# A change to a kernel

A Trainium2 kernel in raw Bass. Each change is traced through the code before it is run; then its result is given, and at the end why.

## The inputs

From the reference program:

~~~python
D_MODEL = 1024
BATCH = 1
SEQ = 256
DEPTH = 2
DEC_BATCH = 1
DEC_SEQ = 512
PAST_LEN = 128
A_HEADS = 4
A_QK_DIM = 64
A_V_DIM = 2 * A_QK_DIM
B_HEADS = 4
B_K_DIM = 64
B_V_DIM = 128
B_GATE_RANK = 16
B_GATE_NORM = 16.0
B_CHUNK = 64
C_HEADS = 4
C_QK_DIM = 128
C_V_DIM = 256
C_CHUNK = 64
C_FGATE_BIAS_LO = 3.0
C_FGATE_BIAS_HI = 6.0
D_FF = 256 * (-(-8 * D_MODEL // (3 * 256)))
Q_BLOCK = 128
EPS = 1e-6
N_EVEN = (DEPTH + 1) // 2
N_ODD = DEPTH // 2
EVEN_IN_SIZES = (A_HEADS * 2 * A_QK_DIM, A_HEADS * 2 * A_QK_DIM, A_HEADS * A_V_DIM,
                 B_HEADS * B_K_DIM, B_HEADS * B_K_DIM, B_HEADS * B_V_DIM, B_HEADS * B_V_DIM, 2 * B_GATE_RANK)
EVEN_IN = sum(EVEN_IN_SIZES)
EVEN_MIX = A_HEADS * A_V_DIM + B_HEADS * B_V_DIM
ODD_IN_SIZES = (C_HEADS * C_QK_DIM, C_HEADS * C_QK_DIM, C_HEADS * C_V_DIM, C_HEADS * C_V_DIM, 4 * C_HEADS)
ODD_IN = sum(ODD_IN_SIZES)
ODD_MIX = C_HEADS * C_V_DIM
kernel_name = 'hybrid_diffattn_gla_mlstm_encoder'
~~~

The reference program's inputs, by name, type and shape:

~~~text
x_prompt: float32 [1, 256, 1024]
x_sample: float32 [1, 512, 1024]
c_prompt: float32 [1, 1024]
c_sample: float32 [1, 1024]
w_mod: float32 [2, 1024, 6144]
b_mod: float32 [2, 6144]
norm1_g: float32 [2, 1024]
norm2_g: float32 [2, 1024]
even_w_in: float32 [1, 1024, 3104]
even_lam_q1: float32 [1, 64]
even_lam_k1: float32 [1, 64]
even_lam_q2: float32 [1, 64]
even_lam_k2: float32 [1, 64]
even_attn_sub_g: float32 [1, 128]
even_gk_w_f: float32 [1, 16, 256]
even_gk_b_f: float32 [1, 256]
even_gk_w_b: float32 [1, 16, 256]
even_gk_b_b: float32 [1, 256]
even_gla_norm_g: float32 [1, 512]
even_w_out: float32 [1, 1024, 1024]
odd_w_in: float32 [1, 1024, 3088]
odd_gate_b: float32 [1, 16]
odd_norm_g: float32 [1, 1024]
odd_w_out: float32 [1, 1024, 1024]
ffn_w_gu: float32 [2, 1024, 5632]
ffn_w_down: float32 [2, 2816, 1024]
final_g: float32 [1024]
~~~

## The kernel

This version passes the check below. Parts that the changes do not touch are left out, as marked.

~~~python
from contextlib import ExitStack, contextmanager
import concourse.bass as bass
from concourse import mybir
F32 = mybir.dt.float32
F32R = mybir.dt.float32r
I32 = mybir.dt.int32
I8 = mybir.dt.int8
BF16 = mybir.dt.bfloat16
ACT = mybir.ActivationFunctionType
ALU = mybir.AluOpType
AX = mybir.AxisListType
P = 128
D = 1024
KD = D // P
DEPTH = 2
SEQS = ((0, 256), (256, 512))
T = 768
TILES = T // P
SEQ_TILES = ((0, 2), (2, 4))
SEQ_OF_TILE = (0, 0, 1, 1, 1, 1)
EPS = 1e-6
# ... lines 22 to 25 left out
FG_FIRST = (0, 8, 16)
UNIT = 256
SLOT = KD * P
SLOTS = 4
A_HEADS, A_QK, A_V = 4, 64, 128
B_HEADS, B_K, B_V, B_RANK, B_NORM, CHUNK = 4, 64, 128, 16, 16.0, 64
C_HEADS, C_QK, C_V = 4, 128, 256
# ... lines 33 to 35 left out
MODT = 6 * KD
Y_PAIRS = (2, 3, 1, 0)
MOD_FIRST = 2 * D
MOD_BLOCK = 512
MOD_KS = 2
MOD_PARTS = KD // MOD_KS
SH1, SC1, G1, SH2, SC2, G2 = (i * KD for i in range(6))
FLOAT_MAX = 3.4028234663852886e38
NARROW_E, NARROW_O = 2 * B_RANK, 4 * C_HEADS
# ... lines 45 to 50 left out
        self.kind, self.slots, self.ks, self.at = kind, slots, ks, at
        self.raw = {"lowrank0": SLOTS, "gates1": SLOTS + 1}.get(name, at % SLOTS)
def plan_units():
    units, at = [], 0
    def add(name, numbers, kind, ks=KD):
# ... lines 56 to 77 left out
def build(nc, w, outs):
    units = plan_units()
    phase = {}
# ... lines 81 to 83 left out
    with ctx:
        cursor = [(nc.sbuf_base + 31) // 32 * 32]
        def at(name, offset, shape, dt=F32):
            return nc.alloc_sbuf_tensor_at(name, shape, dt, offset=offset)
# ... lines 88 to 97 left out
        ROW = T * 4
        KB = 1024
# ... lines 100 to 102 left out
        R = region(SLOTS * SLOT * 4)
        W = region(SLOTS * SLOT * 4)
        raw = at("raw", R, [P, SLOTS * SLOT])
        w_lo = at("w_lo", R, [P, SLOTS * SLOT], F32R)
        w_hi = at("w_hi", W, [P, SLOTS * SLOT], F32R)
        LEAD = 16
        H = region(2 * KD * (ROW + 4 * LEAD))
        hs_hi = at("hs_hi", H, [P, KD, LEAD + T], F32R)
        hs_lo = at("hs_lo", H + KD * (ROW + 4 * LEAD), [P, KD, LEAD + T], F32R)
        h_hi, h_lo = hs_hi[:, :, LEAD:LEAD + T], hs_lo[:, :, LEAD:LEAD + T]
        Z = region(90 * KB)
# ... lines 114 to 118 left out
        x_rows = at("x_rows", Z + 24 * KB, [P, TILES, D])
        square = [at(f"square{b}", Z + (2 * GT + b) * ROW, [P, T]) for b in range(2)]
        square_sum = at("square_sum", Z + (2 * GT + 2) * ROW, [P, T])
        rstd_diag = at("rstd_diag", Z + 57 * KB, [P, TILES, P])
        normed = [at(f"normed{b}", Z + 76 * KB + b * ROW, [P, T]) for b in range(2)]
# ... lines 124 to 130 left out
        late_acc = [at(f"late_acc{b}", Z + (68 + 4 * b) * KB, [P, 2, MOD_BLOCK]) for b in range(2)]
        turned_acc = at("turned_acc", Z + 86 * KB, [P, 2 * MOD_BLOCK])
        block_sums = own("block_sums", [P, 2, 2, MOD_BLOCK // 32])
        fold = own("fold", [P, P])
        ident = own("ident", [P, P])
        ones = own("ones", [P, P])
        b_cols = own("b_cols", [P, DEPTH * MODT])
# ... lines 138 to 144 stand in the diff
        dummy = own("dummy", [P, 1])
        G = region(2048)
        gk_w = at("gk_w", G, [2 * B_RANK, 2, B_HEADS * B_K])
        gate_b = own("gate_b", [P, 1])
        GR = 32 + C_HEADS
        f_row = at("f_row", F, [GR, T])
# ... lines 151 to 153 left out
        sum_sq = own("sum_sq", [P, 24])
        in_range = own("in_range", [P, 24])
        rstd = own("rstd", [P, 24])
        gates_lo = own("gates_lo", [P, KD, 4, C_HEADS])
# ... lines 158 to 212 left out
        def tri_len(d, i):
            first, n = SEQ_TILES[SEQ_OF_TILE[i]]
# ... lines 215 to 223 left out
        junk_o = at("junk_o", small + 64, [P, C_V])
        z_co = at("z_co", small + 64 + 4 * C_V, [P, C_HEADS, TILES, C_V])
# ... lines 226 to 233 stand in the diff
        def pair(g):
            return bank[2 * g][:, 0:256], bank[2 * g + 1][:, 0:512]
        def wide_pair(g):
            return bank[2 * g][:, 0:258], bank[2 * g + 1][:, 0:512]
        def wide_seq(ap, s):
            return ap[:, LEAD - 2:LEAD + 256] if s == 0 else ap[:, LEAD + 256:LEAD + T]
        NORM_AT = {1: (0, 1), 2: (1, 0), 3: (1, 1)}
        def seq(ap, s):
            return ap[:, SEQS[s][0]:SEQS[s][0] + SEQS[s][1]]
        def sem(name):
            return ctx.enter_context(nc.semaphore(name))
        raw_loaded = [sem(f"raw_loaded{b}") for b in range(SLOTS + 2)]
        wide_loaded = [sem(f"wide_loaded{k}") for k in range(KD)]
        mod_loaded = [sem(f"mod_loaded{b}") for b in range(2)]
        row_taken = sem("row_taken")
        fold_ready = sem("fold_ready")
        sums_ready = sem("sums_ready")
        hi_ready = sem("hi_ready")
        unit_split = sem("unit_split")
        mod_full = sem("mod_full")
        mod_ready = sem("mod_ready")
        group_full = sem("group_full")
        free_act = sem("free_act")
        free_dve = sem("free_dve")
# ... lines 258 to 264 stand in the diff
        c_ready = sem("c_ready")
        dve_step = sem("dve_step")
        acc_step = [sem(f"acc_step{s}") for s in range(2)]
        act_step = sem("act_step")
        sq_ready = sem("sq_ready")
        sq_summed = sem("sq_summed")
        mean_full = sem("mean_full")
        mean_ready = sem("mean_ready")
        root_ready = sem("root_ready")
        rdiag_ready = sem("rdiag_ready")
        rstd_full = sem("rstd_full")
        normed_ready = sem("normed_ready")
        h_hi_ready = sem("h_hi_ready")
        h_ready = sem("h_ready")
# ... lines 279 to 289 left out
        tr_free = sem("tr_free")
        y_scaled = sem("y_scaled")
        root_inverse = sem("root_inverse")
# ... lines 293 to 343 left out
        rows_zero = sem("rows_zero")
# ... lines 345 to 407 left out
        def seq_chunks(s):
            first, n = SEQS[s][0] // CHUNK, SEQS[s][1] // CHUNK
            return first, n
        STATE_GROUPS = []
        for step in range(SEQS[1][1] // CHUNK - 1):
            for d in range(2):
                group = []
                for p in range(2):
                    for s in range(2):
                        first, n = seq_chunks(s)
# ... lines 418 to 427 left out
        def slot_of(tile, u):
            if u.kind == "narrow":
                return narrow[u.name][0 if tile is raw else 1 if tile is w_hi else 2][:]
            return tile[:, u.raw * SLOT:u.raw * SLOT + u.slots * SLOT]
        def unit_parts(u):
            r, hi, lo = slot_of(raw, u), slot_of(w_hi, u), slot_of(w_lo, u)
            if u.name.startswith("gates"):
                r = r[:, 0:KD * NARROW_O].rearrange("p (k a h) -> p k a h", k=KD, a=4)
                hi, lo = (wt.rearrange("p (k a h) -> p k a h", k=KD, a=4)[:, :, :, 0:C_HEADS] for wt in (hi, lo))
                return r, hi, lo
            n = KD * NARROW_E if u.name.startswith("lowrank") else u.ks * P * u.slots
            return r[:, 0:n], hi[:, 0:n], lo[:, 0:n]
# ... lines 440 to 447 left out
        def mod_column(l, c):
            return bank[7][:, (l * MODT + c) * 2:(l * MODT + c) * 2 + 2]
# ... lines 450 to 456 stand in the diff
        mods_at, sums_at, done_at = {}, {}, {}
        EARLY = 6 * MOD_PARTS
        spread = []
        for name, n, count in (("bqk0", 0, 2), ("bqk0", 1, 3), ("bqk0", 2, 2), ("bqk0", 3, 3), ("lowrank0", 0, 2),
# ... lines 461 to 476 left out
        N_EARLY = EARLY // MOD_PARTS
# ... lines 478 to 531 left out
        assert sum(c for (i, _), c in steps_at.items()) - even_steps == len(ODD_PLAN)
        def rows(weight):
            return weight.rearrange("(k p) c -> p k c", p=P)
        block = ctx.enter_context(nc.Block())
        @block.sync
        def _(sp):
            sp.dma_start(c_rows[0:8, :], w["c_prompt"].rearrange("l (c p) -> (l c) p", p=P)).then_inc(c_loaded, 16)
            sp.dma_start(c_rows[8:16, :], w["c_sample"].rearrange("l (c p) -> (l c) p", p=P)).then_inc(c_loaded, 16)
            def load(u, parts):
                if u.prior is not None:
                    sp.wait_ge(group_full, units[u.prior].g1)
                for dst, src in parts:
                    sp.dma_start(dst, src).then_inc(raw_loaded[u.raw], 16)
            def columns(name, src, first, width=None, only=None):
                for u in phase[name] if only is None else (only,):
                    c = width or u.slots * P
                    half = u.ks // 2
                    dst = slot_of(raw, u)[:, 0:u.ks * c].rearrange("p (k c) -> p k c", k=u.ks)
                    load(u, [(dst[:, k:k + half, :], src[:, k:k + half, first + u.n * c:first + (u.n + 1) * c])
                             for k in (0, half)])
            def gu(l, g):
                src = rows(w["ffn_w_gu"][l])
                for u in phase[f"gu{l}{g}"]:
                    c = u.n % 2 * FF + (FG_FIRST[g] + u.n // 2) * P
                    dst = slot_of(raw, u).rearrange("p (k c) -> p k c", k=KD)
                    load(u, [(dst[:, k:k + KD // 2, :], src[:, k:k + KD // 2, c:c + P]) for k in (0, KD // 2)])
            def down(l, g):
                ks = FG_TILES[g]
                src = rows(w["ffn_w_down"][l, FG_FIRST[g] * P:(FG_FIRST[g] + ks) * P, :])
# ... lines 561 to 574 stand in the diff
                    columns(f"ak{l}", src, 512)
                    columns(f"bg{l}", src, 2560)
                    columns(f"av{l}", src, 1024)
                    columns(f"outb{l}", rows(w["even_w_out"][l // 2][D // 2:, :]), 0)
                    columns(f"outa{l}", rows(w["even_w_out"][l // 2][:D // 2, :]), 0)
                else:
                    src = rows(w["odd_w_in"][l // 2])
# ... lines 582 to 590 left out
            for t in range(TILES):
                sp.wait_ge(y_ready, t + 1)
                s = SEQ_OF_TILE[t]
                r = (t - SEQ_TILES[s][0]) * P
                sp.dma_start(outs[s][0, r:r + P, :], y_rows[:, t, :]).then_inc(stored, 16)
            sp.wait_ge(stored, 16 * TILES)
        @block.gpsimd
        def _(pool):
            nc.gpsimd.memset(ident[:], 0.0).then_inc(pool_made, 1)
            nc.gpsimd.memset(ones[:], 1.0).then_inc(pool_made, 1)
            pool.wait_ge(pool_made, 1)
            nc.gpsimd.affine_select(out=ident[:], in_=ident[:], compare_op=ALU.not_equal, fill=1.0, base=0,
                                    pattern=[[-1, P]], channel_multiplier=1).then_inc(pool_made, 1)
            nc.gpsimd.memset(gk_w[:], 0.0).then_inc(pool_made, 1)
# ... lines 605 to 648 left out
            def mod_loads(first, stop):
                for m in range(first, stop):
# ... lines 651 to 655 left out
                    src = rows(w["w_mod"][l])[:, part * MOD_KS:(part + 1) * MOD_KS, c:c + MOD_BLOCK]
                    pool.dma_start(mod_raw(m)[:], src).then_inc(mod_loaded[m % 2], 16)
            pool.wait_ge(mod_full, KD)
# ... lines 659 to 663 left out
            pool.wait_ge(mod_full, KD + 1 + len(MOD_BLOCKS))
            pool.wait_ge(x_spilled, 32)
            pool.wait_ge(h_ready, BEFORE_ODD + ALL_NORMED)
            nc.gpsimd.memset(narrow["gates1"][1][:].bitcast(F32), 0.0).then_inc(rows_zero, 1)
            for row in (i_row, lf_row, m_row):
                nc.gpsimd.memset(row[:], 0.0).then_inc(rows_zero, 1)
            nc.gpsimd.memset(z_cv[:, :, :, C_V:C_V + 1].rearrange("p h t o -> p (h t o)"), 1.0).then_inc(rows_zero, 1)
# ... lines 671 to 675 left out
        def _(pe):
            mm = nc.tensor.matmul
# ... lines 678 to 680 left out
                for by, count in u.before[m]:
                    pe.wait_ge(free[by], count)
# ... lines 683 to 694 stand in the diff
                for s in range(2):
                    pe.wait_ge(acc_step[s], KD * (b + 1))
                pe.wait_ge(mod_ready, b + 1)
                if b >= N_EARLY:
                    pe.wait_ge(fold_ready, 5)
                    pe.wait_ge(sums_ready, b - N_EARLY + 1)
                    mm(fold_bank(b), fold[:], block_sums[:, b % 2, :, :].rearrange("p s c -> p (s c)"), start=True, stop=True
                       ).then_inc(mod_full, 1)
                    return
                for m in range(MOD_BLOCK // P):
                    for s in range(2):
# ... lines 706 to 720 stand in the diff
                last.then_inc(mean_full, 1)
            def norm_rows(n):
                for t in range(TILES):
# ... lines 724 to 730 stand in the diff
                return last
            def normal(o, k):
                return (h_hi, h_lo)[o][:, k, :]
            def gated(o, k):
                return (act_hi, act_lo)[o][:, k, :]
            def turned(first):
# ... lines 737 to 743 left out
            def feature_tile(u, operand, before=None, mix=None):
                pe.wait_ge(unit_split, u.i + 1)
# ... lines 746 to 758 left out
            def two_feature_tiles(us, operand, before, mix=None):
                for u in us:
                    pe.wait_ge(unit_split, u.i + 1)
# ... lines 762 to 857 left out
            def mix_even():
# ... lines 859 to 911 left out
                def b_values(it):
# ... lines 913 to 918 left out
                    rows = slice((h % 2) * B_K, (h % 2 + 1) * B_K)
# ... lines 920 to 947 left out
                def a_scores(it):
# ... lines 949 to 953 left out
                    for c in range(2):
                        rows = slice(c * A_QK, (c + 1) * A_QK)
# ... lines 956 to 966 left out
                def a_values(it):
                    t, h = ATT_ITERS[it]
                    s = SEQ_OF_TILE[t]
                    first, nb = SEQ_TILES[s]
# ... lines 971 to 995 left out
            def mix_odd():
# ... lines 997 to 1012 left out
                def values(n, t):
# ... lines 1014 to 1021 left out
                    first, nt = SEQ_TILES[SEQ_OF_TILE[t]]
# ... lines 1023 to 1029 left out
                for step in ODD_PLAN:
# ... lines 1031 to 1049 left out
                    elif step[0] == "turn":
# ... lines 1051 to 1054 left out
                        for m in range(2):
                            turn_tile(pair(2 + m), lambda t: h_o[:, h, t, m * P:(m + 1) * P]).then_inc(mix_full, 1)
# ... lines 1057 to 1065 left out
            pe.wait_ge(pool_made, 3)
            pe.wait_ge(c_loaded, 32)
            transpose(bank[3][:, 0:16], c_rows[:], ident[0:16, 0:16]).then_inc(cols_full, 1)
            pe.wait_ge(c_ready, 1)
            pe.wait_ge(lam_row, 1)
            mm(bank[2][:, 0:1], ones[0:1, :], lam_s[0:1, 3:4], start=True, stop=True)
# ... lines 1072 to 1089 stand in the diff
            token_units(phase["bv0"], mix)
            feature_units("aq0", mix=mix)
# ... lines 1092 to 1100 left out
            feature_units("cq1", norm=2)
            narrow_unit("gates1", P)
            feature_units("ck1", mix=mix)
            token_units(odd_units, mix)
            feature_units("out1", lambda k: pe.wait_ge(mix_lo, KD + k + 1), turned_odd, mix)
# ... lines 1106 to 1112 stand in the diff
                if t >= 4:
                    pe.wait_ge(y_ready, t - 3)
# ... lines 1115 to 1121 left out
        def _(act):
            fn = nc.scalar.activation
            steps = [0]
            def link(ins):
                steps[0] += 1
                ins.then_inc(act_step, 1)
                act.wait_ge(act_step, steps[0])
            splits = [0]
            def split_to(i):
                while splits[0] < len(units):
# ... lines 1132 to 1137 stand in the diff
                        act.wait_ge(rows_zero, 1)
                    fn(hi, r, ACT.Copy).then_inc(hi_ready, 1)
                    splits[0] += 1
            def mix_steps(u, slot, mix):
                if mix is not None:
                    for _ in range(steps_at.get((u.i, slot), 0)):
                        next(mix)
            def run(us, take, mix=None):
                for u in us:
                    split_to(u.i - 2)
# ... lines 1148 to 1177 left out
            def take_low(u):
                act.wait_ge(group_full, u.g1)
                for s in range(2):
                    last = fn(seq(low, s), pair(u.pair)[s][0:NARROW_E, :], ACT.Copy)
                last.then_inc(free_act, 1)
            def take_nothing(u):
# ... lines 1184 to 1190 stand in the diff
                    if u.n == KD - 1:
                        fn(dummy[:], ones[:, 0:1], ACT.Sqrt)
                    if n in NORM_AT:
                        l, i = NORM_AT[n]
                    if n in NORM_AT and u.n == 0:
                        act.wait_ge(mod_ready, 7 if l == 0 else 1 + len(MOD_BLOCKS))
                        fn(hs_hi[:, :, LEAD - 2:LEAD], mod[l][:, (SH1, SH2)[i]:(SH1, SH2)[i] + KD, :], ACT.Copy).then_inc(shift_hi, 1)
# ... lines 1198 to 1210 left out
            def norm(n, i):
                if n in NORM_AT:
                    split_to(first_units(n)[0].i - 2)
                act.wait_ge(mean_ready, n + 1)
                fn(mean_sq[:], mean_sq[:], ACT.Sqrt).then_inc(root_ready, 1)
                if n in NORM_AT:
                    split_to(first_units(n)[0].i - 1)
                if i is None:
                    return
                if n in NORM_AT:
                    act.wait_ge(rstd_full, TILES * (n + 1))
                    for s in range(2):
# ... lines 1223 to 1229 stand in the diff
                        else:
                            act.wait_ge(group_full, first_units(n)[1].g1)
                    for s in range(2):
                        last = fn(seq(h_hi[:, f, :], s), seq(normed[f % 2], s), ACT.Identity,
                                  bias=mod[n // 2][:, (SH1, SH2)[i] + f, s:s + 1])
# ... lines 1235 to 1240 stand in the diff
            def turned(n, dst, out, gain):
                act.wait_ge(mix_full, n + 1)
                for s in range(2):
                    last = fn(seq(dst, s), out[s], ACT.Copy, scale=gain)
                last.then_inc(mix_hi, 1)
            def hidden(l, g):
                a0 = hidden_before[l, g]
                def take(u):
# ... lines 1249 to 1258 left out
                    else:
                        act.wait_ge(free_dve, u.free[0][1])
                        fn(act_hi[:, j, :], prod[:], ACT.Copy).then_inc(act_hi_ready, 1)
                return take
            def mix_even():
# ... lines 1264 to 1313 left out
                def exponentials(it):
# ... lines 1315 to 1318 left out
                    for c in range(2):
                        act.wait_ge(biased_ready, 2 * it + c + 1)
                        fn(probs[it % 2][c][:, 0:n], biased[it % 2][c][:, 0:n], ACT.Exp, scale=-1.0,
                           bias=neg_max[:, it, c:c + 1], accum_out=denom[:, it, c:c + 1]).then_inc(probs_ready, 1)
# ... lines 1323 to 1330 left out
                def squares(it):
# ... lines 1332 to 1335 left out
                    fn(junk[:, 0:A_V], o_a(t, h), ACT.Square, scale=2.0 ** -20,
                       accum_out=sum_sq[:, it:it + 1]).then_inc(oa_squared, 1)
# ... lines 1338 to 1352 left out
            def mix_odd():
# ... lines 1354 to 1377 left out
                for step in ODD_PLAN:
                    if step == "gates":
# ... lines 1380 to 1382 left out
                        fn(e_row[:], e_row[:], ACT.Ln, bias=1.0).then_inc(rows_soft, 1)
                    elif step == "rows":
# ... lines 1385 to 1387 left out
                        fn(m_row[:], m_row[:], ACT.Exp, scale=-1.0).then_inc(rows_exp, 1)
# ... lines 1389 to 1417 left out
                            diagonal(n + 1, t + 2)
                    yield
# ... lines 1420 to 1440 stand in the diff
                def checked(n):
                    act.wait_ge(mod_full, KD + 1 + b)
                    return dest(n)
                return checked
            def feed_forward(l):
# ... lines 1446 to 1453 stand in the diff
            run(phase["lowrank0"], take_low)
            run(phase["bv0"], take_tokens(lambda n, t: z_bv[:, n, t, :]), mix)
# ... lines 1456 to 1478 left out
            act.wait_ge(root_inverse, 5)
# ... lines 1480 to 1485 left out
        def _(dve):
            v = nc.vector
            steps = [0]
            def link(ins):
                steps[0] += 1
                ins.then_inc(dve_step, 1)
                dve.wait_ge(dve_step, steps[0])
            splits = [0]
            def split_to(i):
                while splits[0] < len(units):
# ... lines 1496 to 1501 stand in the diff
                        link(v.tensor_tensor(gates_lo[:], r, hi.bitcast(F32), ALU.subtract))
                        link(v.memset(slot_of(w_lo, u).bitcast(F32), 0.0))
                        v.tensor_copy(lo, gates_lo[:]).then_inc(unit_split, 1)
                    else:
                        v.tensor_tensor(lo, r, hi.bitcast(F32), ALU.subtract).then_inc(unit_split, 1)
                    splits[0] += 1
            def modulate(m):
                b, part = MOD_ORDER[m]
                l, c0 = MOD_BLOCKS[b]
                dve.wait_ge(mod_loaded[m % 2], 16 * (m // 2 + 1))
                for kk in range(MOD_KS):
                    k = part * MOD_KS + kk
                    for s in range(2):
                        acc, c = mod_acc(b)[:, s, :], c_cols[:, k, s:s + 1]
                        last_of[s] += 1
                        if k == 0:
                            if s == 0 and b >= 2:
                                dve.wait_ge(mod_full, KD + b)
                            ins = v.tensor_scalar(acc, mod_raw(m)[:, kk, :], c, None, ALU.mult)
                        else:
                            dve.wait_ge(acc_step[s], last_of[s] - 1)
                            ins = v.scalar_tensor_tensor(acc, mod_raw(m)[:, kk, :], c, acc, ALU.mult, ALU.add)
                        ins.then_inc(acc_step[s], 1)
            last_of = [0, 0]
            def sum_blocks(b):
                for s in range(2):
                    dve.wait_ge(acc_step[s], KD * (b + 1))
                link(v.transpose(turned_acc[:], mod_acc(b).rearrange("p s c -> p (s c)")))
                v.tensor_reduce(block_sums[:, b % 2, :, :].rearrange("p s c -> p (s c)"),
                                turned_acc[:].rearrange("p (c i) -> p c i", i=32), AX.X, ALU.add).then_inc(sums_ready, 1)
            def complete(n, l, c0, c1):
# ... lines 1533 to 1539 stand in the diff
                            last = v.tensor_tensor(mod[l][r, c0:c1, s], sums[r, s, :, q], b_cols[r, l * MODT + c0:l * MODT + c1], ALU.add)
                    else:
                        last = v.tensor_tensor(mod[l][:, c0:c1, s], columns[:, c0:c1, s], b_cols[:, l * MODT + c0:l * MODT + c1], ALU.add)
                for i, (sc, g) in enumerate(((SC1, N1), (SC2, N2))):
                    a, z = max(c0, sc), min(c1, sc + KD)
                    if a < z:
                        link(last)
                        for s in range(2):
                            last = v.scalar_tensor_tensor(gain[l][i][:, a - sc:z - sc, s], mod[l][:, a:z, s], 1.0,
                                                          v_cols[:, g + l * KD + a - sc:g + l * KD + z - sc], ALU.add, ALU.mult)
                last.then_inc(mod_ready, 1)
            def run(us, take=None, mix=None):
                for u in us:
# ... lines 1553 to 1558 left out
                    for slot in range(n):
# ... lines 1560 to 1565 left out
                        if mix is not None:
                            for _ in range(steps_at.get((u.i, slot), 0)):
                                next(mix)
                        if u.kind == "token" and slot == 5:
                            split_to(u.i - 1)
# ... lines 1571 to 1587 stand in the diff
                for t in range(TILES):
                    v.tensor_scalar(rstd_diag[:, t, :], ident[:], mean_sq[:, t:t + 1], None, ALU.mult).then_inc(rdiag_ready, 1)
                if n in NORM_AT:
                    split_to(first_units(n)[0].i - 1)
                dve.wait_ge(rstd_full, TILES * (n + 1))
                rows = pair(2)
                if n in NORM_AT:
                    dve.wait_ge(rstd_taken, n)
                    rows = seq(rstd_wide, 0), seq(rstd_wide, 1)
                def scaled(f):
                    for s in range(2):
                        m = v.scalar_tensor_tensor(seq(normed[f % 2], s), seq(x[:, f, :], s), gain[l][i][:, f, s:s + 1],
                                                   rows[s], ALU.mult, ALU.mult)
                    m.then_inc(normed_ready, 1)
                def rest(f):
                    dve.wait_ge(h_hi_ready, h_before[l, i] + f + 1)
                    for s in range(2):
                        m = v.scalar_tensor_tensor(seq(h_lo[:, f, :], s), seq(normed[f % 2], s),
                                                   mod[l][:, (SH1, SH2)[i] + f, s:s + 1],
                                                   seq(h_hi[:, f, :], s).bitcast(F32), ALU.add, ALU.subtract)
                    m.then_inc(h_ready, 1)
                for f in range(KD):
                    if f >= 2:
                        dve.wait_ge(h_ready, h_before[l, i] + f - 1)
                    scaled(f)
                    if f >= 1:
                        rest(f - 1)
                    if n in NORM_AT and f == 4:
                        take_first(n, first_units(n)[0])
                rest(KD - 1)
            def rstd_chain(n, inv, q=slice(None)):
# ... lines 1619 to 1621 left out
                v.tensor_scalar(rstd[:, q], rstd[:, q], EPS * tiny, None, ALU.add).then_inc(squares_in, 1)
# ... lines 1623 to 1705 left out
            def mix_even():
# ... lines 1707 to 1710 left out
                for step in range(N_GATE):
# ... lines 1712 to 1716 left out
                    if part == 0:
                        bias = v_cols[:, (GKF, GKB)[d] + p:(GKF, GKB)[d] + p + 1]
# ... lines 1719 to 1869 left out
            def gate_columns():
                dve.wait_ge(ocols_full, 1)
                columns = bank[6][:, 0:2 * TILES * GR].rearrange("p (n g) -> p n g", g=GR)
# ... lines 1873 to 1875 left out
            def mix_odd():
                def decays(k, i):
# ... lines 1878 to 1882 left out
                    first, nt = SEQ_TILES[s]
# ... lines 1884 to 1894 left out
                def weigh(k, i):
# ... lines 1896 to 1898 left out
                    first, nt = SEQ_TILES[s]
# ... lines 1900 to 1932 left out
                for step in ODD_PLAN:
# ... lines 1934 to 1955 left out
                    else:
# ... lines 1957 to 1960 left out
                                weigh(k + 1, i - 1)
                        take(k, i)
# ... lines 1963 to 1968 stand in the diff
                                       ALU.mult, ALU.add, lam_s[0:1, m:m + 1]).then_inc(lam_dot, 1)
# ... lines 1970 to 1996 stand in the diff
            run(phase["outb0"], residual(G1, 0), mix)
            run(phase["outa0"], residual(G1, 0, 1), mix)
            norm(1, 0, 1)
            feed_forward(0)
            norm(2, 1, 0)
# ... lines 2002 to 2031 left out
~~~

## The check

Each version is built for the chip and then run in the instruction-level simulator with its race detector on. The run must end, and the outputs must be finite and agree with the reference within bounds. A version can fail by a data race, a semaphore race, a deadlock, NaN or inf, wrong values, a read of memory that it has not written, or a refusal by the build. The simulator fills memory that was never written with NaN and refuses most reads of bytes that still belong to an earlier tile.

## Change 1, to the kernel above

~~~diff
--- before.py
+++ after.py
@@ -138,7 +138,10 @@
         v_cols = own("v_cols", [P, 57])
         c_cols = own("c_cols", [P, KD, 2])
         F = region(ROW)
-        mod_row = at("mod_row", H + 24576, [2, MOD_FIRST])
+        mod_row = at("mod_row", Z + 70 * KB, [P, MOD_BLOCK])
+        c_pad = at("c_pad", Z + 48 * KB, [P, KD, 32])
+        square_junk = [at(f"square_junk{b}", W + (2 + b) * SLOT * 4, [P, D]) for b in range(2)]
+        scaled_x = at("scaled_x", H + KD * (ROW + 4 * LEAD), [P, KD, LEAD + T])[:, :, LEAD:LEAD + T]
         mod = [own(f"mod{l}", [P, MODT, 2]) for l in range(DEPTH)]
         gain = [[own(f"gain{l}{i}", [P, KD, 2]) for i in range(2)] for l in range(DEPTH)]
         mean_sq = own("mean_sq", [P, TILES])
@@ -226,8 +229,8 @@
         i_row, lf_row, e_row, m_row = (at(n, small + 64 + 4 * C_V + r * ROW, [GR, T])
                                        for r, n in enumerate(("i_row", "lf_row", "e_row", "m_row")))
         assert small + 64 + 4 * C_V + 24 * KB <= Z + 90 * KB
-        narrow = {"lowrank0": (at("low_raw", Z + 64 * KB, [P, KD * NARROW_E]), at("low_hi", Z + 65 * KB, [P, KD * NARROW_E], F32R),
-                               at("low_lo", Z + 64 * KB, [P, KD * NARROW_E], F32R)),
+        narrow = {"lowrank0": (at("low_raw", Z + 68 * KB, [P, KD * NARROW_E]), at("low_hi", Z + 69 * KB, [P, KD * NARROW_E], F32R),
+                               at("low_lo", Z + 68 * KB, [P, KD * NARROW_E], F32R)),
                   "gates1": (at("gates_raw", O + TRI * 4 + 4 * KB, [P, KD * NARROW_O]), at("gates_hi", O, [P, SLOT], F32R),
                              at("gates_part", O + TRI * 4, [P, SLOT], F32R))}
         bank = [ctx.enter_context(nc.psum_tensor(f"bank{i}", [P, 512], F32)) for i in range(8)]
@@ -258,7 +261,11 @@
         c_loaded = sem("c_loaded")
         consts_loaded = sem("consts_loaded")
         late_loaded = sem("late_loaded")
-        x_loaded = sem("x_loaded")
+        x_loaded = [sem(f"x_loaded{s}") for s in range(2)]
+        pad_zero = sem("pad_zero")
+        tokens_squared = sem("tokens_squared")
+        scaled_ready = sem("scaled_ready")
+        first_shift = sem("first_shift")
         pool_made = sem("pool_made")
         cols_full = sem("cols_full")
         cols_done = sem("cols_done")
@@ -450,7 +457,7 @@
         MOD_BLOCKS = [(l, c) for l in range(DEPTH) for c in range(MOD_FIRST if l == 0 else 0, 6 * D, MOD_BLOCK)]
         MOD_ORDER = [(b, part) for b in range(len(MOD_BLOCKS)) for part in range(MOD_PARTS)]
         first_blocks = [b for b, (l, c) in enumerate(MOD_BLOCKS) if l == 0]
-        wide = [at(f"wide{k}", H + k * 8192 if k < 3 else (W, W + 8192, Z, Z + 8192, Z + 16384)[k - 3], [P, MOD_FIRST])
+        wide = [at(f"wide{k}", H + k * 8192 if k < 3 else Z + (0, 8, 16, 49, 60)[k - 3] * KB, [P, MOD_FIRST])
                 for k in range(KD)]
         def slots_of(u):
             return 2 * TILES if u.kind == "token" else 2
@@ -561,14 +568,18 @@
                 for u in phase[f"down{l}{g}"]:
                     dst = slot_of(raw, u)[:, 0:ks * P].rearrange("p (k c) -> p k c", k=ks)
                     load(u, [(dst[:, k0:k1, :], src[:, k0:k1, u.n * P:(u.n + 1) * P]) for k0, k1 in ((0, ks // 2), (ks // 2, ks))])
-            sp.dma_start(x_rows[:, 0:2, :], w["x_prompt"][0].rearrange("(t p) d -> p t d", p=P)).then_inc(x_loaded, 16)
-            sp.dma_start(x_rows[:, 2:6, :], w["x_sample"][0].rearrange("(t p) d -> p t d", p=P)).then_inc(x_loaded, 16)
+            sp.dma_start(x_rows[:, 0:2, :], w["x_prompt"][0].rearrange("(t p) d -> p t d", p=P)).then_inc(x_loaded[0], 16)
+            sp.dma_start(x_rows[:, 2:6, :], w["x_sample"][0].rearrange("(t p) d -> p t d", p=P)).then_inc(x_loaded[1], 16)
             for k in range(KD):
+                if k == KD - 2:
+                    for u in phase["bqk0"][:2]:
+                        columns("bqk0", rows(w["even_w_in"][0]), 1536, only=u)
                 sp.dma_start(wide[k][:], w["w_mod"][0, k * P:(k + 1) * P, 0:MOD_FIRST]).then_inc(wide_loaded[k], 16)
             for l in range(DEPTH):
                 if l % 2 == 0:
                     src = rows(w["even_w_in"][l // 2])
-                    columns(f"bqk{l}", src, 1536)
+                    for u in phase[f"bqk{l}"][2:]:
+                        columns(f"bqk{l}", src, 1536, only=u)
                     columns(f"lowrank{l}", src, 3072, NARROW_E)
                     columns(f"bv{l}", src, 2048)
                     columns(f"aq{l}", src, 0)
@@ -683,12 +694,13 @@
             def modulate_first(k):
                 pe.wait_ge(wide_loaded[k], 16)
                 for c in range(4):
-                    last = mm(bank[4 + c][0:2, :], c_cols[:, k, :], wide[k][:, c * 512:(c + 1) * 512], start=(k == 0), stop=(k == KD - 1))
+                    last = mm(bank[4][32 * c:32 * c + 32, :], c_pad[:, k, :], wide[k][:, c * MOD_BLOCK:(c + 1) * MOD_BLOCK],
+                              start=(k == 0), stop=(k == KD - 1))
                 last.then_inc(mod_full, 1)
             def turn_rows():
-                pe.wait_ge(row_taken, 4)
-                for c in range(2 * KD):
-                    last = transpose(mod_column(0, c), mod_row[:, c * P:(c + 1) * P], ident[0:2, 0:2])
+                pe.wait_ge(row_taken, 2)
+                for m in range(MOD_BLOCK // P):
+                    last = transpose(bank[5][:, m * P:(m + 1) * P], mod_row[:, m * P:(m + 1) * P], ident[:])
                 last.then_inc(mod_full, 1)
             def sum_mods(b):
                 l, c0 = MOD_BLOCKS[b]
@@ -706,15 +718,11 @@
                         last = mm(mod_column(l, c0 // P + m)[:, s:s + 1], mod_acc(b)[:, s, m * P:(m + 1) * P], ones[:, 0:1],
                                   start=True, stop=True)
                 last.then_inc(mod_full, 1)
-            def norm_sums(n):
-                norm_means(n)
-                if n != 4:
-                    norm_rows(n)
             def norm_means(n):
-                pe.wait_ge(sq_summed, (KD - 2) * (n + 1))
+                pe.wait_ge(sq_summed, (KD - 2) * n)
                 for t in range(TILES):
                     mm(mean_bank(n)[:, t:t + 1], square_sum[:, t * P:(t + 1) * P], ones[:, 0:1], start=True, stop=True)
-                pe.wait_ge(sq_ready, KD * (n + 1))
+                pe.wait_ge(sq_ready, KD * n)
                 for t in range(TILES):
                     last = mm(mean_bank(n)[:, TILES + t:TILES + t + 1], square[(KD - 1) % 2][:, t * P:(t + 1) * P], ones[:, 0:1],
                               start=True, stop=True)
@@ -724,7 +732,7 @@
                     s = SEQ_OF_TILE[t]
                     c = (t - SEQ_TILES[s][0]) * P
                     pe.wait_ge(rdiag_ready, TILES * n + t + 1)
-                    mm(pair(2)[s][:, c:c + P], ones[:], rstd_diag[:, t, :], start=True, stop=True).then_inc(rstd_full, 1)
+                    mm(pair(2 if n else 3)[s][:, c:c + P], ones[:], rstd_diag[:, t, :], start=True, stop=True).then_inc(rstd_full, 1)
             def split_product(out, k, K, stationary, moving):
                 for n, (a, b) in enumerate(((0, 0), (0, 1), (1, 0))):
                     last = mm(out, stationary[a], moving[b], start=(k == 0 and n == 0), stop=(k == K - 1 and n == 2))
@@ -1072,18 +1080,22 @@
             pe.wait_ge(consts_loaded, 16 * 9)
             transpose(bank[2][:, 8:65], v_rows[:], ident[0:57, 0:57])
             transpose(bank[2][:, 128:128 + DEPTH * MODT], b_rows[:], ident[0:DEPTH * MODT, 0:DEPTH * MODT]).then_inc(cols_full, 1)
-            pe.wait_ge(x_loaded, 32)
+            for s in range(2):
+                pe.wait_ge(x_loaded[s], 16)
             for f in range(KD):
                 if f >= 2:
                     pe.wait_ge(tr_free, f - 1)
                 else:
                     pe.wait_ge(cols_done, 1)
                 turn_tile(pair(f % 2), lambda t: x_rows[:, t, f * P:(f + 1) * P]).then_inc(tr_full, 1)
-                if f >= 1:
-                    modulate_first(f - 1)
-            modulate_first(KD - 1)
+                if f == 3:
+                    modulate_first(0)
+                    norm_rows(0)
+                if f == 5:
+                    modulate_first(1)
+            for k in range(2, KD):
+                modulate_first(k)
             turn_rows()
-            norm_sums(0)
             mix = mix_even()
             feature_units("bqk0", after_norm(0))
             narrow_unit("lowrank0", NARROW_E)
@@ -1106,7 +1118,7 @@
             for g in range(FG):
                 feature_units(f"gu1{g}", norm=3 if g == 0 else None)
                 down_units(1, g)
-            norm_sums(4)
+            norm_means(4)
             for t in range(TILES):
                 if t == 3:
                     pe.wait_ge(mean_ready, 5)
@@ -1132,6 +1144,9 @@
                     u = units[splits[0]]
                     if u.prior is not None and u.prior > i:
                         return
+                    split_next()
+            def split_next():
+                    u = units[splits[0]]
                     act.wait_ge(raw_loaded[u.raw], u.loaded)
                     r, hi, _ = unit_parts(u)
                     if u.name == "gates1":
@@ -1184,7 +1199,7 @@
                 pass
             def square_tile(n, f):
                 if f >= 3:
-                    act.wait_ge(sq_summed, (KD - 2) * n + f - 2)
+                    act.wait_ge(sq_summed, (KD - 2) * (n - 1) + f - 2)
                 fn(square_sum[:] if f == 0 else square[f % 2][:], x[:, f, :], ACT.Square).then_inc(sq_ready, 1)
             def squares_of(n):
                 def take(u):
@@ -1223,7 +1238,7 @@
                         last = fn(seq(rstd_wide, s), pair(2)[s], ACT.Copy)
                     last.then_inc(rstd_taken, 1)
                 for f in range(KD):
-                    act.wait_ge(normed_ready, KD * n + f + 1)
+                    act.wait_ge(normed_ready, KD * (n - 1) + f + 1)
                     if n in NORM_AT:
                         if f < KD - 1:
                             act.wait_ge(plain_read, (KD - 1) * (n - 1) + f + 1)
@@ -1235,6 +1250,14 @@
                     last.then_inc(h_hi_ready, 1)
                     if n in NORM_AT and f == 5:
                         first_shifted(n, first_units(n)[0])
+            def first_norm():
+                act.wait_ge(mod_ready, 1)
+                for f in range(KD):
+                    act.wait_ge(scaled_ready, f + 1)
+                    for s in range(2):
+                        last = fn(seq(h_hi[:, f, :], s), seq(scaled_x[:, f, :], s), ACT.Identity,
+                                  scale=gain[0][0][:, f, s:s + 1], bias=mod[0][:, SH1 + f, s:s + 1])
+                    last.then_inc(h_hi_ready, 1)
             def root(n, q=slice(None)):
                 act.wait_ge(squares_in, n)
                 fn(rstd[:, q], rstd[:, q], ACT.Sqrt).then_inc(roots_out, 1)
@@ -1420,21 +1443,32 @@
             for n, name in enumerate(("even_lam_q1", "even_lam_k1", "even_lam_q2", "even_lam_k2")):
                 act.dma_start(lam_in[:, n, :], w[name]).then_inc(lam_loaded, 16)
             act.wait_ge(cols_full, 1)
-            fn(c_cols[:].rearrange("p k s -> p s k"), bank[3][:, 0:16].rearrange("p (s k) -> p s k", s=2), ACT.Silu
+            fn(c_cols[:].rearrange("p k s -> p s k"), bank[3][:, 0:16].rearrange("p (s k) -> p s k", s=2), ACT.Silu)
+            act.wait_ge(pad_zero, 1)
+            fn(c_pad[:, :, 0:2].rearrange("p k s -> p s k"), bank[3][:, 0:16].rearrange("p (s k) -> p s k", s=2), ACT.Silu
                ).then_inc(c_ready, 1)
             act.wait_ge(lam_dot, 2)
             fn(lam_s[0:1, 0:2], lam_s[0:1, 0:2], ACT.Exp).then_inc(lam_exp, 1)
+            act.wait_ge(x_loaded[0], 16)
+            for t in (0, 2, 3):
+                if t == 2:
+                    act.wait_ge(x_loaded[1], 16)
+                if t:
+                    act.wait_ge(tokens_squared, t - 1)
+                fn(square_junk[0][:], x_rows[:, t, :], ACT.Square, accum_out=sum_sq[:, t:t + 1]).then_inc(tokens_squared, 1)
+            act.wait_ge(pool_made, 2)
+            fn(dummy[:], ones[:, 0:1], ACT.Sqrt)
+            act.wait_ge(mean_ready, 1)
+            fn(mean_sq[:], mean_sq[:], ACT.Sqrt).then_inc(root_ready, 1)
             for q in range(KD):
                 act.wait_ge(tr_full, q + 1)
                 for s in range(2):
                     last = fn(seq(x[:, q, :], s), pair(q % 2)[s], ACT.Copy)
                 last.then_inc(tr_free, 1)
-                act.wait_ge(tr_free, q + 1)
-                square_tile(0, q)
+            for _ in range(2):
+                split_next()
             act.wait_ge(mod_full, KD)
-            for c in (0, 1):
-                fn(mod_row[:, c * 512:(c + 1) * 512], bank[4 + c][0:2, :], ACT.Copy).then_inc(row_taken, 1)
-            split_to(-1)
+            fn(mod_row[:, 0:256], bank[4][:, 0:256], ACT.Copy).then_inc(row_taken, 1)
             def spill():
                 act.dma_start(x_kept, x[:].rearrange("p k t -> p (k t)")).then_inc(x_spilled, 16)
             def after_mods(b, dest):
@@ -1446,8 +1480,9 @@
                 for g in range(FG):
                     run(phase[f"gu{l}{g}"], hidden(l, g))
                     run(phase[f"down{l}{g}"], squares_of(2 * l + 2) if g + 1 == FG else take_nothing)
+            act.wait_ge(tr_free, KD)
             spill()
-            norm(0, 0)
+            first_norm()
             act.wait_ge(x_spilled, 16)
             mix = mix_even()
             run(phase["bqk0"], take_features(lambda n: z_b[:, n, :], lambda n: B_K ** -0.5 if n < 2 else 1.0))
@@ -1496,6 +1531,9 @@
                     u = units[splits[0]]
                     if u.prior is not None and u.prior > i:
                         return
+                    split_next()
+            def split_next():
+                    u = units[splits[0]]
                     dve.wait_ge(hi_ready, u.i + 1)
                     r, hi, lo = unit_parts(u)
                     if u.name.startswith("gates"):
@@ -1533,7 +1571,11 @@
                 dve.wait_ge(mod_full, KD + 1 + n)
                 columns = bank[7][:, 2 * l * MODT:2 * (l + 1) * MODT].rearrange("p (c s) -> p c s", s=2)
                 for s in range(2):
-                    if n > N_EARLY:
+                    if n == 0:
+                        first = bank[5][:].rearrange("p (m c r) -> p c m r", m=4, c=4)[:, :, :, s]
+                        last = v.tensor_tensor(mod[0][:, 0:2 * KD, s].rearrange("p (c m) -> p c m", c=4), first,
+                                               b_cols[:, 0:2 * KD].rearrange("p (c m) -> p c m", c=4), ALU.add)
+                    elif n > N_EARLY:
                         sums = fold_bank(n - 1).rearrange("p (s c q) -> p s c q", s=2, q=4)
                         for q in range(4):
                             r = slice(32 * q, 32 * q + 32)
@@ -1571,17 +1613,53 @@
                     if take and extra:
                         take(u)
             def add_squares(n, f):
-                dve.wait_ge(sq_ready, KD * n + f + 1)
+                dve.wait_ge(sq_ready, KD * (n - 1) + f + 1)
                 if f > 1:
-                    dve.wait_ge(sq_summed, (KD - 2) * n + f - 1)
+                    dve.wait_ge(sq_summed, (KD - 2) * (n - 1) + f - 1)
                 v.tensor_tensor(square_sum[:], square_sum[:], square[f % 2][:], ALU.add).then_inc(sq_summed, 1)
             def mean_root(n):
-                dve.wait_ge(mean_full, n + 1)
+                dve.wait_ge(mean_full, n)
                 link(v.tensor_scalar(mean_sq[:], mean_bank(n)[:, 0:TILES], 1.0 / D, EPS, ALU.mult, ALU.add))
                 v.scalar_tensor_tensor(mean_sq[:], mean_bank(n)[:, TILES:2 * TILES], 1.0 / D, mean_sq[:], ALU.mult, ALU.add
                                        ).then_inc(mean_ready, 1)
                 dve.wait_ge(root_ready, n + 1)
                 v.reciprocal(mean_sq[:], mean_sq[:]).then_inc(root_inverse, 1)
+            def first_root():
+                dve.wait_ge(x_loaded[1], 16)
+                for t in (4, 5):
+                    link(v.tensor_tensor_reduce(square_junk[1][:], x_rows[:, t, :], x_rows[:, t, :], 1.0, 0.0,
+                                                ALU.mult, ALU.add, sum_sq[:, t:t + 1]))
+                dve.wait_ge(tokens_squared, 3)
+                v.tensor_scalar(mean_sq[:], sum_sq[:, 0:TILES], 1.0 / D, EPS, ALU.mult, ALU.add).then_inc(mean_ready, 1)
+                dve.wait_ge(root_ready, 1)
+                v.reciprocal(mean_sq[:], mean_sq[:]).then_inc(root_inverse, 1)
+                dve.wait_ge(root_inverse, 1)
+                for t in range(TILES):
+                    v.tensor_scalar(rstd_diag[:, t, :], ident[:], mean_sq[:, t:t + 1], None, ALU.mult).then_inc(rdiag_ready, 1)
+            def first_scale():
+                dve.wait_ge(rstd_full, TILES)
+                for f in range(KD):
+                    dve.wait_ge(tr_free, f + 1)
+                    for s in range(2):
+                        last = v.tensor_tensor(seq(scaled_x[:, f, :], s), seq(x[:, f, :], s), pair(3)[s], ALU.mult)
+                    last.then_inc(scaled_ready, 1)
+            def first_norm():
+                def shifted(f):
+                    dve.wait_ge(scaled_ready, f + 1)
+                    for s in range(2):
+                        m = v.tensor_scalar(seq(normed[f % 2], s), seq(scaled_x[:, f, :], s), gain[0][0][:, f, s:s + 1],
+                                            mod[0][:, SH1 + f, s:s + 1], ALU.mult, ALU.add)
+                    m.then_inc(first_shift, 1)
+                dve.wait_ge(mod_ready, 1)
+                shifted(0)
+                for f in range(KD):
+                    if f + 1 < KD:
+                        if f:
+                            dve.wait_ge(h_ready, f)
+                        shifted(f + 1)
+                    dve.wait_ge(h_hi_ready, f + 1)
+                    dve.wait_ge(first_shift, f + 1)
+                    v.tensor_tensor(h_lo[:, f, :], normed[f % 2][:], h_hi[:, f, :].bitcast(F32), ALU.subtract).then_inc(h_ready, 1)
             def norm(n, l, i):
                 mean_root(n)
                 dve.wait_ge(root_inverse, n + 1)
@@ -1963,6 +2041,7 @@
                         if k + 1 < len(STEPS) and i == TILES - 1:
                             weigh(k + 1, i)
                     yield
+            v.memset(c_pad[:], 0.0).then_inc(pad_zero, 1)
             dve.wait_ge(lam_loaded, 16 * 4)
             for m in range(2):
                 v.tensor_tensor_reduce(lam_in[:, 2 * m, :], lam_in[:, 2 * m, :], lam_in[:, 2 * m + 1, :], 1.0, 0.0,
@@ -1970,27 +2049,31 @@
             dve.wait_ge(lam_exp, 1)
             link(v.tensor_tensor(lam_s[0:1, 2:3], lam_s[0:1, 0:1], lam_s[0:1, 1:2], ALU.subtract))
             v.tensor_scalar(lam_s[0:1, 3:4], lam_s[0:1, 2:3], LAM_INIT, None, ALU.add).then_inc(lam_row, 1)
+            dve.wait_ge(x_loaded[0], 16)
+            link(v.tensor_tensor_reduce(square_junk[1][:], x_rows[:, 1, :], x_rows[:, 1, :], 1.0, 0.0,
+                                        ALU.mult, ALU.add, sum_sq[:, 1:2]))
             dve.wait_ge(cols_full, 2)
             v.tensor_copy(lam[:], bank[2][:, 0:1])
             v.tensor_copy(v_cols[:], bank[2][:, 8:65])
             v.tensor_copy(b_cols[:], bank[2][:, 128:128 + DEPTH * MODT]).then_inc(cols_done, 1)
             dve.wait_ge(cols_done, 1)
-            for q in range(2, KD):
-                add_squares(0, q - 1)
-            dve.wait_ge(mod_full, KD)
-            for c in (2, 3):
-                v.tensor_copy(mod_row[:, c * 512:(c + 1) * 512], bank[4 + c][0:2, :]).then_inc(row_taken, 1)
-            split_to(-1)
-            complete(0, 0, 0, 2 * KD)
+            dve.wait_ge(pool_made, 3)
+            first_root()
             dve.wait_ge(pool_made, 14)
             link(v.tensor_scalar(v_cols[:, SUBG:SUBG + 1], v_cols[:, SUBG:SUBG + 1], 1.0 - LAM_INIT, None, ALU.mult))
             link(v.tensor_copy(band[:], band_i[:]))
             link(v.scalar_tensor_tensor(band[:], band[:], -1.0, band[:], ALU.mult, ALU.min))
+            first_scale()
+            for _ in range(2):
+                split_next()
+            dve.wait_ge(mod_full, KD)
+            v.tensor_copy(mod_row[:, 256:512], bank[4][:, 256:512]).then_inc(row_taken, 1)
+            complete(0, 0, 0, 2 * KD)
             def feed_forward(l):
                 for g in range(FG):
                     run(phase[f"gu{l}{g}"], hidden(l, g))
                     run(phase[f"down{l}{g}"], residual(G2, l, 2 * l + 2 if g + 1 == FG else None))
-            norm(0, 0, 0)
+            first_norm()
             mix = mix_even()
             run(phase["bqk0"] + phase["lowrank0"])
             run(phase["bv0"] + phase["aq0"] + phase["ak0"] + phase["bg0"] + phase["av0"], None, mix)
~~~

### Trace

1. Inventory, in diff order.
   - Buffers: `mod_row` becomes [P,512] at Z+70K. New are `c_pad` (Z+48K), `square_junk` (W+8K, W+12K) and `scaled_x` (over `hs_lo`). `lowrank0` moves to Z+68..70K.
   - Semaphores: `x_loaded` becomes two; `pad_zero`, `tokens_squared`, `scaled_ready`, `first_shift` are new.
   - `wide` moves: H for 0-2, Z+0, 8, 16, 49, 60K for 3-7.
   - SP loads bqk0 units 0 and 1 before `wide[6]`.
   - PE: `modulate_first` writes four 32-row strips of bank 4; `turn_rows` makes four 128x128 transposes into bank 5. `norm_sums` goes, `norm_means` counts shift by one norm, and norm 0 rows go to `pair(3)`. The loop over f is reordered.
   - ACT: `split_next`, shifted counts, `first_norm`, three token squares, early root.
   - DVE: `split_next`, the n==0 arm of `complete`, `first_root`, `first_scale`, `first_norm`, the `c_pad` memset, and the old norm 0 removed.

2. Z layout. wide3-5 take 0..24K and `x_rows` 24..48K. `c_pad` is 8*32*4 = 1 KB at 48..49K, wide6 49..57K, `rstd_diag` 6*128*4 = 3 KB at 57..60K, wide7 60..68K. `low_raw` and `low_lo` are at 68..69K, `low_hi` at 69..70K, `mod_row` at 70..72K, `normed` at 76..82K. No two of these overlap. The constants' row buffers may lie in left-out lines; their addresses are not printed.

3. H layout. One half is 8*(3072+64) = 25088 bytes. wide0-2 end at 24576, below `scaled_x` at 25088. `h_hi` does overlay wide0-2, but ACT writes it after `mod_ready` 1. That follows `mod_full` KD+1, after every wide matmul.

4. `late_acc[0]` is Z+68..72K, over the lowrank weights and `mod_row`. Could DVE write it while PE still reads `low_lo`? If it serves late blocks, as its name says, its first block is b=6, and `dve.wait_ge(mod_full, KD + b)` demands 14: eight, turn_rows, and five block sums. The fifth block is complete only at m=19. The printed spread gives 10 through bqk0 and 2 at lowrank0, 12 in all, so that sum follows lowrank0. MATMULs complete in order, as the Trainium skill states on the tensor engine page. `mod_acc` itself is left out.

5. W layout. `square_junk` takes w_hi slots 2 and 3. The two `split_next` calls write slots 0 and 1 only. ACT later writes slot 3, where DVE put squares; those are linked before `mean_ready` 1, and ACT has waited for it. Slot 2 was ACT's own junk, and DVE learnt of it through `tokens_squared`. Both are ordered.

6. Raw loads. `columns(..., only=u)` uses `u.n`, so units 0 and 1 fetch the right columns, two DMAs each. Their order per `raw_loaded` semaphore is unchanged. Units 2 and 3 have no prior and are split by ACT's `split_to(u.i - 2)`; DVE's matching call is in left-out lines.

7. `c_pad`. DVE memset incs `pad_zero`; ACT waits for it, writes columns 0:2, incs `c_ready`; PE waits `c_ready` 1. Columns 2..31 are zero, so every output strip is finite. `c_cols` is written by the preceding ACT instruction in the strict FIFO; DVE reads it after `mod_full` waits that follow `c_ready`.

8. Strip matmuls. M=32 with outputs at 0, 32, 64, 96 are legal column tiles. `start` at k=0 clears bank 4 by quadrant, so no strip clears another. The PSUM page allows different column tiles in one bank.

9. Turn. `mod_row[32c+s, 128m+p]` lands at `bank[5][p, 128m+32c+s]`. The view `(m c r) -> p c m r` at r=s gives [c,m]; the destination index 4c+m is column 512c+128m. Correct. `row_taken` reaches 2, matching PE's wait. `gain[0][0]` comes from SC1=8..16, inside 0..16, before `mod_ready` 1.

10. Reads of bank 4. ACT reads `bank[4][:, 0:256]` and DVE `bank[4][:, 256:512]`, each after `mod_full` KD. Does anything order them? ACT reaches its read after its copies and splits, DVE after `split_next`; neither waits for the other's copy. The earlier code used banks 4,5 on ACT and 6,7 on DVE. The PSUM page says that on the chip even ScalarE-read against VectorE-read on one bank and quadrant raises `PSUM_COLLISION`, disjoint columns included. It is a real hazard on hardware. For a memory race detector both accesses are reads of different bytes, after the last writer. Whether the check flags it is not shown.

11. Squares. ACT does t=0,2,3 with waits none, 1, 2; DVE does 1,4,5 under `link`. DVE waits `tokens_squared` 3 before reading six columns. PE no longer needs `square_sum` for norm 0. `ones` is covered by `pool_made` 2, `ident` by 3.

12. Progress. DVE's `first_root` needs `x_loaded`, `tokens_squared` 3 and `cols_done`; none needs `tr_free`. ACT gets `mean_ready` 1, gives `root_ready`, then copies tiles. PE at f=3 needs `tr_free` 2, then `rdiag_ready` 6, which DVE gives before waiting `rstd_full`. PE then goes on to f=4..7, giving ACT `tr_full` 8 and DVE `tr_free` 8. `split_next` on DVE waits for `hi_ready`, which ACT gives before `mod_full`. No cycle in printed lines; pool's path to 14 is left out.

13. `pair(3)` is banks 6,7, and `mod_column` is bank 7. Could a block sum overwrite rstd? It needs `acc_step` from DVE, after `first_scale`. Bank 5 is read by `complete` before PE gets `h_ready`, so PE's work from bqk0 on cannot reuse it early.

14. `first_norm`. DVE waits `scaled_ready` and `mod_ready`. shifted(2) reuses `normed[0]` after `h_ready` 1; shifted(7) reuses `normed[1]` after `h_ready` 6. `h_lo[f]` overwrites `scaled_x[f]` after `h_hi_ready` f+1 (ACT's read) and `first_shift` f+1 (DVE's read). Last f=7 waits 8 and 8.

15. Counts. `normed_ready`, `sq_ready`, `sq_summed`, `mean_full` all drop norm 0 at producer and consumer: n=1 starts at 0, n=4 wants `mean_full` 4. `mean_ready`, `root_ready`, `root_inverse` keep one from `first_root`, so norm 4 ends at 5. `rdiag_ready` and `rstd_full` keep six. `h_hi_ready` and `h_ready` keep eight. `spill` waits `tr_free` 8 for x.

16. Weighing. Arithmetic, counts and lifetimes close. The riskiest new access for values is `h_lo` over `scaled_x`, closed by `dve.wait_ge(h_hi_ready, f + 1)` and `dve.wait_ge(first_shift, f + 1)`. The open point is step 10: a shared-bank pair of reads, which would fail as B if the check models read-against-read conflicts. No write is involved, so a pass is the likelier forecast.

Verdict before the run: it passes the check (chance of passing: 64 in 100).

### Result

The version failed with a data race.

~~~text
PsumBankConflict: PSUM bank conflict (core 0): Activation READ(bank4) and the earlier DVE READ(bank4) both use PSUM bank 4, partitions 0-31, and nothing orders them: the earlier instruction is DVE instruction #46 and engine Activation is only synchronized with DVE instructions through #24.
Prior Instruction I-15609 : DVE TensorCopy wait:S[mod_full]>=8 out=[dt.float32@mod_row_86_set+256:[[512, 128], [1, 256]]] in=[dt.float32@bank4_set+256:[[512, 128], [1, 256]]]  update:S[row_taken]++1
Current Instruction I-13555 : ACT Activation wait:S[mod_full]>=8 out=[dt.float32@mod_row_86_set:[[512, 128], [1, 256]]] in=[dt.float32@bank4_set:[[512, 128], [1, 256]], 0, 1, 0] func=ActivationFunctionType.Copy  update:S[row_taken]++1
~~~

## Trying a fix

Step 10 found it: the Activation read of `bank[4][:, 0:256]` and DVE instruction #46, the read of `bank[4][:, 256:512]`, both wait only for `mod_full` 8; ACT knows DVE through #24. The repair tried here orders the two copies; PE's `row_taken` count of 2 can stay.

~~~diff
--- before.py
+++ after.py
@@ -2068,4 +2068,5 @@
                 split_next()
             dve.wait_ge(mod_full, KD)
+            dve.wait_ge(row_taken, 1)
             v.tensor_copy(mod_row[:, 256:512], bank[4][:, 256:512]).then_inc(row_taken, 1)
             complete(0, 0, 0, 2 * KD)
~~~

DVE's copy now starts after ACT's copy completes, and DVE's own increment comes after the wait, so only ACT can supply the count of 1. ACT's copy needs `mod_full` 8 and its two splits, none of which waits for this DVE copy, so no cycle appears. `row_taken` still reaches 2. What remains is a fault hidden behind this one, mainly overlaps of the moved buffers with addresses in left-out lines. Chance of passing: 77 in 100.

The patched version passed the check.

The run confirms that `dve.wait_ge(row_taken, 1)` before DVE's copy closes the bank 4 conflict, and the check found no second fault behind it; the patched version was not run on a chip. The patch cures the fault and keeps all of change 1. Another place to mend is ACT's copy, which could take all of `bank[4]` in place of DVE's copy, with PE then waiting for `row_taken` 1.

## Why change 1 failed

The deciding rule is on the PSUM page of the Trainium skill: two engines must be kept apart per bank and 32-partition quadrant, two reads of disjoint columns included. Before the change nothing ordered the copies either, but ACT took banks 4 and 5 and DVE banks 6 and 7. On a chip the harm comes when the reads overlap in time: the page measures mostly wrong data for colliding readers.

The trace in hindsight. Step 10 cited the right rule, then set it aside: "For a memory race detector both accesses are reads of different bytes". That assumed without evidence that the check compares bytes and ignores read pairs. `[P, 512]` in F32 fills a whole 2 KiB bank, so columns 0:256 and 256:512 necessarily share it, across all four quadrants.

Step 16 then turned this into "No write is involved, so a pass is the likelier forecast", which does not follow from the cited rule.

Recounts that hold include the 25088-byte half of H in step 3 and the norm counts of step 15.

To carry over. When a change packs results from several PSUM banks into one, recheck every pair of engines that evacuates them: disjoint columns, or two reads, still need an order if they share a bank and quadrant.
